# A change to a kernel

A Trainium2 kernel in raw Bass. Each change is traced through the code before it is run; then its result is given, and at the end why.

## The inputs

From the reference program:

~~~python
D_MODEL = 1024
BATCH = 1
SEQ = 256
DEPTH = 2
GRID_W = 64
CTX_LEN = 256
HEAD_DIM = 64
BRANCH_WIDTH = D_MODEL // 2
N_BRANCH = 4
DIFF_HEADS = BRANCH_WIDTH // (2 * HEAD_DIM)
NA_HEADS = BRANCH_WIDTH // HEAD_DIM
NA_KH = 8
NA_KW = 16
GQA_Q_HEADS = BRANCH_WIDTH // HEAD_DIM
GQA_KV_HEADS = 2
SWA_Q_HEADS = BRANCH_WIDTH // HEAD_DIM
SWA_KV_HEADS = 2
SWA_WINDOW = 128
Q_BLOCK = 128
D_FF = ((8 * D_MODEL // 3 + 255) // 256) * 256
FFN_RES_WEIGHT = 0.5
ROPE_THETA = 10000.0
NORM_EPS = 1e-6
N_MOD = 9
kernel_name = "hybrid_gated_branch_dit_block"
_drawn_inputs = setup_inputs
def setup_inputs(seed: int = 0) -> dict:
    key = jax.random.key(seed)
    ks = jax.random.split(key, 20)
    _, in_width = _segments()
    f32 = jnp.float32
    def w(k, shape, fan_in, mult=1.0):
        return jax.random.normal(k, shape, f32) * (mult * fan_in ** -0.5)
    def gain(k, shape):
        return 1.0 + 0.05 * jax.random.normal(k, shape, f32)
    return {
        "x": jax.random.normal(ks[0], (BATCH, SEQ, D_MODEL), f32),
        "c": jax.random.normal(ks[1], (BATCH, D_MODEL), f32),
        "ctx": jax.random.normal(ks[2], (BATCH, CTX_LEN, D_MODEL), f32),
        "c_ctx": jax.random.normal(ks[3], (D_MODEL,), f32),
        "w_mod": w(ks[4], (DEPTH, D_MODEL, N_MOD * D_MODEL), D_MODEL, 0.5),
        "b_mod": 0.02 * jax.random.normal(ks[5], (DEPTH, N_MOD * D_MODEL), f32),
        "norm_gain": gain(ks[6], (DEPTH, 6, D_MODEL)),
        "ffn_w_gate": w(ks[7], (DEPTH, 2, D_MODEL, D_FF), D_MODEL),
        "ffn_w_up": w(ks[8], (DEPTH, 2, D_MODEL, D_FF), D_MODEL),
        "ffn_w_down": w(ks[9], (DEPTH, 2, D_FF, D_MODEL), D_FF),
        "w_in": w(ks[10], (DEPTH, D_MODEL, in_width), D_MODEL),
        "w_branch": w(ks[11], (DEPTH, N_BRANCH, BRANCH_WIDTH, D_MODEL), BRANCH_WIDTH),
        "w_out": w(ks[12], (DEPTH, D_MODEL, D_MODEL), D_MODEL),
        "diff_lambda": 0.1 * jax.random.normal(ks[13], (DEPTH, 4, HEAD_DIM), f32),
        "diff_subln": gain(ks[14], (DEPTH, 2 * HEAD_DIM)),
        "na_bias": 0.1 * jax.random.normal(ks[15], (DEPTH, NA_HEADS, 2 * NA_KH - 1, 2 * NA_KW - 1), f32),
        "qk_norm": gain(ks[16], (DEPTH, 2, HEAD_DIM)),
        "sink": 0.5 * jax.random.normal(ks[17], (DEPTH, SWA_Q_HEADS), f32),
    }
def setup_inputs(seed=0):
    import zlib
    import numpy as np
    out = dict(_drawn_inputs(seed))
    spreads = {}
    factors = {'diff_lambda': 4.549,
     'diff_subln': 2.866,
     'na_bias': 32.311,
     'qk_norm': 8.0,
     'sink': 63.607}
    for name, (base, spread) in spreads.items():
        noise = np.random.default_rng([zlib.crc32(name.encode()), seed]).standard_normal(out[name].shape)
        drawn = base * np.exp(spread * noise) if base else spread * noise
        out[name] = jnp.asarray(drawn.astype(out[name].dtype))
    for name, factor in factors.items():
        out[name] = (out[name] * factor).astype(out[name].dtype)
    return out
~~~

## The kernel

This version passes the check below. Parts that the changes do not touch are left out, as marked.

~~~python
import math
from contextlib import ExitStack
import numpy as np
import concourse.bass as bass
from concourse import mybir
F32 = mybir.dt.float32
F32R = mybir.dt.float32r
ALU = mybir.AluOpType
ACT = mybir.ActivationFunctionType
AX = mybir.AxisListType
P = 128
D = 1024
DEPTH = 2
S_X = 256
S_C = 256
S_ALL = S_X + S_C
GRID_W = 64
HD = 64
KT = D // P
BW = D // 2
BT = BW // P
# ... lines 22 to 28 left out
SCALE = HD ** -0.5
MASKED = -1e30
UNIT = 8 * P
SLOTS = 4
AHEAD = 2
DOWN_K = (6, 5, 6, 5)
# ... lines 35 to 40 stand in the diff
for _name, _w in (("c", KT * 2), ("b_mod", DEPTH * MODT * 2), ("gain", DEPTH * 6 * KT), ("lam", DEPTH * 4 * HD),
                  ("subln", DEPTH), ("qk_gain", DEPTH * 2), ("sink", DEPTH * 8), ("cos", S_X), ("sin", S_X),
                  ("ident", P), ("pairs", P), ("mask", 2 * 2 * P)):
# ... lines 44 to 52 left out
    at, starts = 0, {}
# ... lines 54 to 68 left out
        self.sem, self.base = sem, base
    def at(self, k):
        return self.base + k
# ... lines 72 to 74 left out
    def new(self, name, total):
        if name not in self.sems:
            self.sems[name] = self.ctx.enter_context(self.nc.semaphore(name))
            self.counts[name] = 0
        s = Signal(self.sems[name], self.counts[name])
        self.counts[name] += total
        return s
def past(k):
    return not isinstance(k, int) or k > 0
# ... lines 84 to 90 left out
def build(nc, tokens, small, weights, w_mod, na_rows, h_kept, out, stop=None):
    STARTS, N_UNITS = unit_starts()
    with ExitStack() as ctx:
# ... lines 94 to 96 left out
        def place(name, shape, dt, at):
            return nc.alloc_sbuf_tensor_at(name, [P] + shape, dt, offset=start + at)
        KB = 1024
        at = 0
# ... lines 101 to 104 left out
        u_high = place("u_high", [KT, S_ALL], F32R, at)
        u_low = place("u_low", [KT, S_ALL], F32R, at + 16 * KB)
# ... lines 107 to 115 left out
        sq = place("sq", [2, S_ALL], F32, at); at += 4 * KB
        rstd = place("rstd", [2, S_ALL], F32, at)
        ssq = place("ssq", [S_ALL], F32, at + 2 * KB)
        na_bias = place("na_bias", [2, 2, S_X], F32, at); at += 4 * KB
        tmp = place("tmp", [2, S_ALL], F32, at); at += 4 * KB
        ones = place("ones", [P], F32, at); at += 512
        stat = place("stat", [2, 6, 2], F32, at); at += 96
        lam = place("lam", [DEPTH, 8], F32, at); at += DEPTH * 32
        eps = place("eps", [2], F32, at); at += 32
# ... lines 125 to 127 left out
        proj = place("proj", [12, S_ALL], F32, big - 16 * KB)
        at_mix = big + 8 * KB
        q_high = place("q_high", [BT, S_ALL], F32R, at_mix)
        q_low = place("q_low", [BT, S_ALL], F32R, at_mix + 8 * KB)
        k_high = place("k_high", [BT, S_ALL], F32R, at_mix + 16 * KB)
        k_low = place("k_low", [BT, S_ALL], F32R, at_mix + 24 * KB)
        v_high = place("v_high", [4, BW], F32R, at_mix + 32 * KB)
# ... lines 135 to 140 stand in the diff
        gate = place("gate", [KT, S_ALL], F32, at_mix + 64 * KB)
        acc = place("acc", [KT, S_ALL], F32, acc_at)
        silu_g = place("silu_g", [2, S_ALL], F32, acc_at)
# ... lines 144 to 146 left out
        ps = ctx.enter_context(nc.psum_tensor("ps", [P, 8, 512], F32))
        def sm(name, layer=0, n=1):
            a, w = SMALL[name]
            w //= n
            return smalls[:, a + layer * w:a + (layer + 1) * w]
# ... lines 152 to 155 left out
        pairs = sm("pairs")
        gain_of = [smv("gain", l, DEPTH, "p (a k) -> p a k", a=6) for l in range(DEPTH)]
        b_mod = smv("b_mod", pattern="p (t s) -> p t s", s=2)
        signals = Signals(nc, ctx)
# ... lines 160 to 166 left out
        bias_landed = [signals.new(f"bias_landed{i}", 0) for i in range(2)]
        h_saved = signals.new("h_saved", 0)
        h_back = signals.new("h_back", 0)
        def fetch(sp, n, width, j):
            if not isinstance(n, int) or n >= SLOTS:
                sp.wait_ge(used.sem, n - SLOTS + 1)
            src = weights[n, :, 0:width] if isinstance(n, int) else weights[bass.ds(n, 1), :, 0:width].rearrange("a p w -> (a p) w")
            sp.dma_start(raw[j][:, 0:width // P].rearrange("p a b -> p (a b)"), src).then_inc(landed[j].sem, 16)
        def split_high(act, n, n0, width=8):
            s = n0 % SLOTS
            act.wait_ge(landed[s].sem, (n0 // SLOTS + 1) * 16 + (n - n0) * (16 // SLOTS))
            act.activation(w_high[:, s, 0:width], raw[s][:, 0:width], ACT.Copy).then_inc(high_made.sem, 1)
        def split_low(dve, n, n0, width=8):
            dve.wait_ge(high_made.sem, n + 1)
# ... lines 181 to 187 stand in the diff
                for a, (w, x) in enumerate(terms):
                    if before:
# ... lines 190 to 200 stand in the diff
        mod_landed = [signals.new(f"mod_landed{i}", 0) for i in range(2)]
        mod_used = signals.new("mod_used", 0)
        mod_added = signals.new("mod_added", 0)
# ... lines 204 to 211 left out
        def mod_unit(pe, q, q0, w, c, half, behind):
            if c == 0 and (not isinstance(q, int) or q >= 2 * behind):
                pe.wait_ge(mod_added.sem, q - behind)
            for k in range(KT):
                done = pe.matmul(ps[:, 4 + half, 2 * c:2 * c + 2], w[:, k], silu_c[:, k], start=k == 0, stop=k == KT - 1)
# ... lines 217 to 225 left out
        stages = []
# ... lines 227 to 266 left out
        class Norm(Stage):
# ... lines 268 to 277 left out
            def scalar(self, act):
                T = self.T
                for k in range(KT):
                    if self.h_ready:
                        act.wait_ge(self.h_ready.sem, self.h_ready.at(k + 1))
                    if past(k - 1):
                        act.wait_ge(self.summed.sem, self.summed.at(k - 1))
                    act.activation(sq[:, k % 2, 0:T], h[:, k, 0:T], ACT.Square).then_inc(self.squared.sem, 1)
                make_rstd(act, self.summed, KT, self.rstd_steps, ps[:, 7, 0:T], rstd[:, 0, 0:T], 1.0 / D)
                for k in range(KT):
                    act.wait_ge(self.scaled.sem, self.scaled.at(k + 1))
                    for s, a, b in segments(T):
                        i = act.activation(u_high[:, k, a:b], tmp[:, k % 2, a:b], ACT.Identity,
# ... lines 291 to 296 stand in the diff
                        pe.wait_ge(ones_set.sem, ones_set.at(1))
                    pe.matmul(ps[:, 7, 0:self.T], ones[:, :], sq[:, k % 2, 0:self.T], start=k == 0, stop=k == KT - 1)\
                        .then_inc(self.summed.sem, 1)
            def vector(self, dve):
# ... lines 301 to 307 left out
                def scale(k):
# ... lines 309 to 324 left out
        def make_rstd(act, source, count, steps, total, into, scale, step=0):
            act.wait_ge(source.sem, source.at(count))
            act.activation(into, total, ACT.Ln, scale=scale, bias=eps[:, 0:1]).then_inc(steps.sem, 1)
            act.wait_ge(steps.sem, steps.at(step + 1))
            act.activation(into, into, ACT.Exp, scale=-0.5).then_inc(steps.sem, 1)
# ... lines 330 to 470 left out
        class Residual(Stage):
# ... lines 472 to 483 left out
            def vector(self, dve):
# ... lines 485 to 503 left out
                for k in range(KT):
# ... lines 505 to 507 left out
                    dve.tensor_tensor(h[:, k, 0:self.T], h[:, k, 0:self.T], tmp[:, k % 2, 0:self.T], ALU.add).then_inc(self.h_ready.sem, 1)
        class Branch(Stage):
            def __init__(self, layer, index, T, norm, before):
                self.l, self.index, self.b, self.T, self.norm, self.before = layer, index, BRANCHES[index], T, norm, before
                b = self.b
                self.nk = N_K[b]
                self.tiles = BT + 2 * self.nk
                self.roped, self.normed = b != "B", b == "C"
# ... lines 516 to 524 stand in the diff
                if follows:
# ... lines 526 to 534 stand in the diff
                else:
                    self.staged, self.staged_at = before.taken, len(before.window)
                self.taken = signals.new("product_taken", len(self.window))
# ... lines 538 to 556 left out
                self.probs = signals.new("probs_ready", J)
                self.flipped = signals.new("probs_turned", J)
                self.pt_high = signals.new("probs_high_made", J)
# ... lines 560 to 574 stand in the diff
                if b in "BD":
# ... lines 576 to 593 stand in the diff
                def four(i, base):
                    for c in range(4):
                        n = n1 + base + c
                        if past(4 * i + base + c - 1):
                            pe.wait_ge(self.projected.sem, self.projected.at(4 * i + base + c - 1))
                        w = W[base + c]
                        product(pe, n + 4 * i, n, [(ps[:, 6 + c % 2, 0:w], [(k, k) for k in range(KT)])],
                                lambda k: u_high[:, k, 0:w], lambda k: u_low[:, k, 0:w],
# ... lines 602 to 618 stand in the diff
                if c >= 2:
                    pe.wait_ge(self.merged.sem, self.merged.at(2 * c - 2))
# ... lines 621 to 623 left out
            def tensor(self, pe):
                b, T, J = self.b, self.T, self.J
                if not self.before:
                    self.first_projections(pe)
                else:
                    pe.wait_ge(self.before.y_ready.sem, self.before.y_ready.at(self.before.y_count))
                pe.wait_ge(self.staged.sem, self.staged.at(self.staged_at))
                for tt in range(4):
# ... lines 632 to 650 stand in the diff
                    pe.wait_ge(self.before.merged.sem, self.before.merged.at(KT))
                def scores(j):
                    t, q, key, nkeys = self.steps[j]
# ... lines 654 to 656 left out
                    for s in range(2):
                        rows = slice(s * HD, (s + 1) * HD)
# ... lines 659 to 670 left out
                def mix(j):
                    t, q, key, nkeys = self.steps[j]
# ... lines 673 to 679 stand in the diff
                        for a, (c, vv, pp) in enumerate(terms):
                            m = pe.matmul(ps[:, 4 + j % 2, s * P:(s + 1) * P], vv[:, key // P + c, vt * P:(vt + 1) * P],
# ... lines 682 to 721 stand in the diff
                    act.wait_ge(self.head_summed.sem, self.head_summed.at(i - 1))
                act.activation(sq[:, i % 2, 0:W], proj[:, slot, 0:W], ACT.Square).then_inc(self.head_squared.sem, 1)
            def high_of_qk(self, act, i):
                slot, W, hi, lo = self.prep[i]
                if self.roped:
                    act.wait_ge(self.turned.sem, self.turned.at(i + 1))
                act.activation(hi[:, 0:W], proj[:, slot, 0:W], ACT.Copy).then_inc(self.part_high.sem, 1)
            def scalar(self, act):
                b, T, J = self.b, self.T, self.J
                if not self.before:
                    n1 = STARTS[self.l, "Aproj"]
                    W = [T] * BT + [S_ALL] * 2 * self.nk
                    act.wait_ge(h_saved.sem, h_saved.at(16 * (self.l + 1)))
                    def four(i, base):
                        for c in range(4):
# ... lines 737 to 739 left out
                            slot = 4 * i + base + c
# ... lines 741 to 746 left out
                for tt in range(4):
                    act.wait_ge(self.v_turned.sem, self.v_turned.at(tt + 1))
# ... lines 749 to 764 stand in the diff
                    for i in items:
                        self.high_of_qk(act, i)
                def exps(j):
# ... lines 768 to 774 left out
                    for s in range(2):
                        e = act.activation(prob[:, j % 2, s, 0:nkeys], ps[:, s, 0:nkeys], ACT.Exp,
                                           bias=stat[:, j % 2, 1, s:s + 1], scale=SCALE, accum_out=stat[:, j % 2, 2, s:s + 1])
                    e.then_inc(self.expd.sem, 1)
                def high_of_probs(j):
                    nkeys, ns = self.steps[j][3], 1 if b == "A" else 2
                    act.wait_ge(self.flipped.sem, self.flipped.at(j + 1))
                    if past(j):
                        act.wait_ge(self.mixed.sem, self.mixed.at(j))
                    act.activation(pt_high[:, 0:ns, 0:nkeys], ps[:, 2:2 + ns, 0:nkeys], ACT.Copy).then_inc(self.pt_high.sem, 1)
                def high_of_out(j):
# ... lines 786 to 847 stand in the diff
                dve.wait_ge(used.sem, self.n_mix + c + 1)
                for r in range(2):
                    m = 2 * c + r
                    z = ps[:, b0 + r, 0:T]
                    if self.index == 0:
                        dve.scalar_tensor_tensor(out=acc[:, m, 0:T], in0=gate[:, m, 0:T], scalar=1.0, in1=z,
                                                 op0=ALU.add, op1=ALU.mult).then_inc(self.merged.sem, 1)
# ... lines 855 to 861 left out
            def vector(self, dve):
                b, T, J = self.b, self.T, self.J
# ... lines 864 to 869 left out
                dve.wait_ge(self.staged.sem, self.staged.at(self.staged_at))
                for tt in range(4):
# ... lines 872 to 910 stand in the diff
                    dve.wait_ge(self.maxed.sem, self.maxed.at(j + 1))
                    if b == "D":
                        sink = smv("sink", self.l, DEPTH, "p (t s) -> p t s", s=2)[:, t]
                        dve.scalar_tensor_tensor(out=stat[:, j % 2, 5], in0=stat[:, j % 2, 0], scalar=SCALE, in1=sink,
                                                 op0=ALU.mult, op1=ALU.max).then_inc(self.sums.sem, 1)
                        dve.wait_ge(self.sums.sem, self.sums.at(3 * j + 1))
                        dve.tensor_tensor(stat[:, j % 2, 3], sink, stat[:, j % 2, 5], ALU.subtract).then_inc(self.sunk.sem, 1)
                        dve.tensor_scalar(stat[:, j % 2, 1], stat[:, j % 2, 5], -1.0, None, ALU.mult).then_inc(self.shifted.sem, 1)
                    else:
                        dve.tensor_scalar(stat[:, j % 2, 1], stat[:, j % 2, 0], -SCALE, None, ALU.mult).then_inc(self.shifted.sem, 1)
                def scale_probs(j):
                    nkeys = self.steps[j][3]
                    st = stat[:, j % 2]
                    total = st[:, 2]
# ... lines 925 to 937 left out
                    else:
                        dve.reciprocal(st[:, 3], total).then_inc(self.sums.sem, 1 if b == "D" else 3)
                        dve.wait_ge(self.sums.sem, self.sums.at(3 * j + 3))
# ... lines 941 to 943 left out
                def low_of_probs(j):
                    nkeys, ns = self.steps[j][3], 1 if b == "A" else 2
                    dve.wait_ge(self.pt_high.sem, self.pt_high.at(j + 1))
                    dve.tensor_tensor(pt_low[:, 0:ns, 0:nkeys], ps[:, 2:2 + ns, 0:nkeys], pt_high[:, 0:ns, 0:nkeys], ALU.subtract)\
                        .then_inc(self.pt_low.sem, 1)
# ... lines 949 to 988 stand in the diff
            def pool(self, pool):
                if not self.before:
                    pool.wait_ge(self.norm.ready.sem, self.norm.ready.at(KT))
                    pool.dma_start(h_kept, h[:, :, :]).then_inc(h_saved.sem, 16)
                if self.roped:
                    for i, (slot, W, hi, lo) in enumerate(self.prep):
                        x = proj[:, slot, 0:S_X]
                        pool.wait_ge(self.shuffled.sem, self.shuffled.at(i + 1))
                        pool.tensor_tensor(x, x, sm("cos"), ALU.mult).then_inc(self.cosined.sem, 1)
# ... lines 998 to 1057 left out
        h_ready = None
# ... lines 1059 to 1120 left out
        def _(act):
# ... lines 1122 to 1127 left out
        def _(dve):
# ... lines 1129 to 1131 left out
            for st in stages:
                st.vector(dve)
        @block.tensor
# ... lines 1135 to 1140 stand in the diff
    widths = [("a_q", BW), ("a_k", BW), ("a_v", BW), ("b_q", BW), ("b_k", BW), ("b_v", BW),
              ("c_q", BW), ("c_k", P), ("c_v", P), ("d_q", BW), ("d_k", P), ("d_v", P)] + [(f"gate{i}", D) for i in range(4)]
    seg, at = {}, 0
# ... lines 1144 to 1155 left out
    _, total = unit_starts()
    weights = np.zeros((total, P, UNIT), f)
# ... lines 1158 to 1206 left out
    cos, sin = np.cos(ang), np.sin(ang)
    row = np.arange(P) % HD
    part, half, fr = row // 32, row % 32 // 16, row % 16
# ... lines 1210 to 1217 left out
    rows = S_X // GRID_W
# ... lines 1219 to 1227 left out
def kernel(**inputs):
# ... lines 1229 to 1232 left out
    for name, v in lay_out(inputs).items():
        v = np.ascontiguousarray(v, dtype=np.float32)
        arrays[f"in_{name}"] = v
        args.append(nc.dram_tensor(f"in_{name}", v.shape, F32, kind="ExternalInput").ap())
    args.append(nc.dram_tensor("h_kept", (P, KT, S_ALL), F32, kind="Internal").ap())
    args.append(nc.dram_tensor("out_tokens", (P, KT, S_X), F32, kind="ExternalOutput").ap())
# ... lines 1239 to 1242 left out
~~~

## The check

Each version is built for the chip and then run in the instruction-level simulator with its race detector on. The run must end, and the outputs must be finite and agree with the reference within bounds. A version can fail by a data race, a semaphore race, a deadlock, NaN or inf, wrong values, a read of memory that it has not written, or a refusal by the build. The simulator fills memory that was never written with NaN and refuses most reads of bytes that still belong to an earlier tile.

## Change 1, to the kernel above

~~~diff
--- before.py
+++ after.py
@@ -35,6 +35,8 @@
 DOWN_WIDTH = max(DOWN_K) * P
 MOD_FIRST = 2 * KT
 BRANCHES = "ABCD"
+AHEAD_OF = {True: (4, 2, 3, 2), False: (4, 3, 4, 3)}
+BEHIND_OF = (2, 1, 1, 1)
 N_K = {"A": BT, "B": BT, "C": 1, "D": 1}
 SMALL = {}
 _at = 0
@@ -135,6 +137,8 @@
         v_low = place("v_low", [4, BW], F32R, at_mix + 40 * KB)
         a_high = place("a_high", [KT, S_ALL], F32R, at_mix + 16 * KB)
         a_low = place("a_low", [KT, S_ALL], F32R, at_mix + 32 * KB)
+        o_a = place("o_a", [BT, S_ALL], F32, at_mix)
+        head_rstd = place("head_rstd", [4, S_ALL], F32, at_mix + 48 * KB)
         pt_high = place("pt_high", [2, 4 * P], F32R, at_mix + 48 * KB)
         pt_low = place("pt_low", [2, 4 * P], F32R, at_mix + 52 * KB)
         prob = place("prob", [2, 2, S_ALL], F32, at_mix + 56 * KB)
@@ -181,7 +185,7 @@
             s = n0 % SLOTS
             dve.tensor_tensor(w_low[s][:, 0:width], raw[s][:, 0:width],
                               w_high[:, s, 0:width], ALU.subtract).then_inc(low_made.sem, 1)
-        def product(pe, n, n0, outs, x_high, x_low, first=True, last=True, before=None):
+        def product_high(pe, n, n0, outs, x_high, x_low, first=True, before=None):
             s = n0 % SLOTS
             pe.wait_ge(high_made.sem, n + 1)
             for o, terms in outs:
@@ -190,11 +194,16 @@
                         before(x)
                     pe.matmul(o, w_high[:, s, w], x_high(x), start=first and a == 0, stop=False)
                     pe.matmul(o, w_high[:, s, w], x_low(x), start=False, stop=False)
+        def product_low(pe, n, n0, outs, x_high, last=True):
+            s = n0 % SLOTS
             pe.wait_ge(low_made.sem, n + 1)
             for o, terms in outs:
                 for a, (w, x) in enumerate(terms):
                     done = pe.matmul(o, w_low[s][:, w], x_high(x), start=False, stop=last and a == len(terms) - 1)
             done.then_inc(used.sem, 1)
+        def product(pe, n, n0, outs, x_high, x_low, first=True, last=True, before=None):
+            product_high(pe, n, n0, outs, x_high, x_low, first, before)
+            product_low(pe, n, n0, outs, x_high, last)
         def split_next(act_or_dve, f, n, n0, width=8):
             if n0 + AHEAD < N_UNITS:
                 f(act_or_dve, n + AHEAD, n0 + AHEAD, width)
@@ -291,6 +300,9 @@
                                            bias=mod[:, self.shift + k, s:s + 1])
                     i.then_inc(self.high.sem, 1)
             def tensor(self, pe):
+                if self.h_ready:
+                    self.sums(pe)
+            def sums(self, pe):
                 for k in range(KT):
                     pe.wait_ge(self.squared.sem, self.squared.at(k + 1))
                     if self.l == 0 and self.j == 0 and k == 0:
@@ -516,9 +528,11 @@
                 self.prep = [(BT + i, S_ALL, k_high[:, i], k_low[:, i]) for i in range(self.nk)]
                 self.prep += [(i, T, q_high[:, i], q_low[:, i]) for i in range(BT)]
                 n = len(self.prep)
-                self.steps = [(t, q, 0, S_ALL) for t in range(BT) for q in (0, P)]
-                if T > S_X:
-                    self.steps += [(t, q, S_X, S_C) for t in range(BT) for q in (S_X, S_X + P)]
+                self.steps = []
+                for t in range(BT):
+                    self.steps += [(t, q, 0, S_ALL) for q in (0, P)]
+                    if T > S_X:
+                        self.steps += [(t, q, S_X, S_C) for q in (S_X, S_X + P)]
                 J = self.J = len(self.steps)
                 follows = BRANCHES[index + 1] if index + 1 < len(BRANCHES) else None
                 self.window = [("gate", m, T) for m in range(KT)]
@@ -526,9 +540,19 @@
                     self.window += [("proj", t, T if t < BT else S_ALL) for t in range(BT + 2 * N_K[follows])]
                 self.n_window = STARTS[layer, b + "window"]
                 self.n_mix = STARTS[layer, b + "mix"]
-                self.ahead = (2 if T > S_X else 4) if before else 4
-                rest = len(self.window) - self.ahead
-                self.share = [(self.ahead + rest * j // J, self.ahead + rest * (j + 1) // J) for j in range(J)]
+                self.ahead = AHEAD_OF[T > S_X][index]
+                self.behind = BEHIND_OF[index]
+                weights = [2]
+                for _, _, key, _ in self.steps:
+                    weights += [3, 3] if key == 0 else [2, 2]
+                parts = [(w, part) for w in range(self.ahead, len(self.window) - self.behind) for part in ("high", "low")]
+                self.points, total, done, upto = [], sum(weights), 0, 0
+                for weight in weights:
+                    upto += weight
+                    end = len(parts) * upto // total
+                    self.points.append(parts[done:end])
+                    done = end
+                self.points.append([(w, part) for w in range(len(self.window) - self.behind, len(self.window)) for part in ("high", "low")])
                 if not before:
                     self.projected = signals.new("projected", self.tiles)
                     self.staged, self.staged_at = self.projected, self.tiles
@@ -560,15 +584,15 @@
                 self.pt_low = signals.new("probs_low_made", J)
                 self.mixed = signals.new("values_mixed", J)
                 self.o_high = signals.new("branch_high_made", J)
-                self.o_low = signals.new("branch_low_made", J)
+                self.o_low = signals.new("branch_low_made", J if b != "A" else 0)
                 sub = BT if b == "A" else 0
-                self.sub_joined = signals.new("sub_joined", sub)
                 self.sub_squared = signals.new("sub_squared", sub)
                 self.sub_summed = signals.new("sub_summed", sub)
                 self.sub_rstd = signals.new("sub_rstd", 2 * sub)
                 self.sub_scaled = signals.new("sub_scaled", sub)
                 self.sub_high = signals.new("sub_high_made", sub)
                 self.sub_low = signals.new("sub_low_made", sub)
+                self.o_done = self.o_high if b == "A" else self.o_low
                 self.y_ready, self.y_count = (self.sub_low, BT) if b == "A" else (self.o_low, J)
                 self.gated = signals.new("branch_gated", KT if index else 0)
                 self.merged = signals.new("branch_merged", KT)
@@ -576,18 +600,24 @@
                     self.masked = signals.new("scores_biased" if b == "B" else "scores_masked", 8)
             def carriers(self):
                 keys, queries = list(range(self.nk)), list(range(self.nk, len(self.prep)))
-                out = []
+                out, rotated = [], keys + queries if self.roped else []
                 if self.before:
                     for c in range(BT):
-                        mine = [i for i in keys if (i + BT - self.nk) == c]
-                        out.append(("mix", c, mine))
-                    keys = []
+                        turn = [i for i in rotated if min(i, BT - 1) == c] if self.b == "D" else []
+                        out.append(("mix", c, turn, [] if self.normed else [i for i in keys if i + BT - self.nk == c]))
+                    if not self.normed:
+                        keys = []
+                    if self.b == "D":
+                        rotated = []
                 items = keys + queries
+                n = self.ahead - (self.b == "C")
                 for g in range(self.ahead):
-                    out.append(("gate", g, items[len(items) * g // self.ahead:len(items) * (g + 1) // self.ahead]))
+                    turn = rotated[4 * g:4 * g + 4]
+                    h = g - (self.b == "C")
+                    out.append(("gate", g, turn, items[len(items) * h // n:len(items) * (h + 1) // n] if h >= 0 else []))
                 return out
             def head_items(self, c):
-                return [i for i in range(len(self.prep)) if self.normed and min(i // 2, BT - 1) == c]
+                return [i for i in range(len(self.prep)) if self.normed and i // 2 == c]
             def first_projections(self, pe):
                 W = [self.T] * BT + [S_ALL] * 2 * self.nk
                 n1 = STARTS[self.l, "Aproj"]
@@ -602,17 +632,23 @@
                                 before=(lambda k: pe.wait_ge(self.norm.ready.sem, self.norm.ready.at(k + 1))) if base + c == 0 else None)
                 four(0, 0)
                 repeat(pe, 2, lambda i: four(i, BT))
-            def window_unit(self, pe, w):
+            def window_part(self, pe, w, part):
                 kind, t, W = self.window[w]
                 n = self.n_window + w
+                outs = [(ps[:, 6 + w % 2, 0:W], [(k, k) for k in range(KT)])]
+                if part == "low":
+                    product_low(pe, n, n, outs, lambda k: u_high[:, k, 0:W])
+                    return
                 if w >= 2:
                     pe.wait_ge(self.taken.sem, self.taken.at(w - 1))
                 elif self.before:
                     pe.wait_ge(self.before.merged.sem, self.before.merged.at(6))
                 else:
                     pe.wait_ge(self.projected.sem, self.projected.at(self.tiles))
-                product(pe, n, n, [(ps[:, 6 + w % 2, 0:W], [(k, k) for k in range(KT)])],
-                        lambda k: u_high[:, k, 0:W], lambda k: u_low[:, k, 0:W])
+                product_high(pe, n, n, outs, lambda k: u_high[:, k, 0:W], lambda k: u_low[:, k, 0:W])
+            def window_parts(self, pe, point):
+                for w, part in self.points[point]:
+                    self.window_part(pe, w, part)
             def mix_unit(self, pe, c):
                 if c == 0:
                     pe.wait_ge(self.taken.sem, self.taken.at(len(self.window)))
@@ -632,19 +668,20 @@
                     for c in range(self.nk):
                         v = pe.transpose(ps[:, tt, c * P:(c + 1) * P], proj[:, BT + self.nk + c, tt * P:(tt + 1) * P], ident)
                     v.then_inc(self.v_turned.sem, 1)
-                for kind, c, _ in self.carriers():
+                for kind, c, _, _ in self.carriers():
                     if kind == "gate":
-                        self.window_unit(pe, c)
+                        self.window_part(pe, c, "high")
+                        self.window_part(pe, c, "low")
                         continue
                     self.before.mix_unit(pe, c)
                     for i in self.head_items(c):
                         pe.wait_ge(self.head_squared.sem, self.head_squared.at(i + 1))
-                        if i < 2:
+                        if i < 4:
                             pe.wait_ge(self.v_low.sem, self.v_low.at(i + 1))
                         else:
-                            pe.wait_ge(self.head_rstd.sem, self.head_rstd.at(2 * (i - 2) + 2))
+                            pe.wait_ge(self.head_rstd.sem, self.head_rstd.at(i - 3))
                         W = self.prep[i][1]
-                        pe.matmul(ps[:, i % 2, 0:W], pairs, sq[:, i % 2, 0:W], start=True, stop=True).then_inc(self.head_summed.sem, 1)
+                        pe.matmul(ps[:, i % 4, 0:W], pairs, sq[:, i % 2, 0:W], start=True, stop=True).then_inc(self.head_summed.sem, 1)
                 pe.wait_ge(self.part_low.sem, self.part_low.at(len(self.prep)))
                 pe.wait_ge(self.v_low.sem, self.v_low.at(4))
                 if self.before:
@@ -673,7 +710,7 @@
                     vt = t if self.nk == BT else 0
                     pe.wait_ge(self.pt_low.sem, self.pt_low.at(j + 1))
                     if past(j - 1):
-                        pe.wait_ge(self.o_low.sem, self.o_low.at(j - 1))
+                        pe.wait_ge(self.o_done.sem, self.o_done.at(j - 1))
                     for s in range(1 if b == "A" else 2):
                         terms = [(c, vv, pp) for c in range(nkeys // P)
                                  for vv, pp in ((v_high, pt_high), (v_high, pt_low), (v_low, pt_high))]
@@ -682,40 +719,52 @@
                                           pp[:, s, c * P:(c + 1) * P], start=a == 0, stop=a == len(terms) - 1)
                     m.then_inc(self.mixed.sem, 1)
                 scores(0)
+                self.window_parts(pe, 0)
                 for j in range(J):
-                    a, z = self.share[j]
-                    half = (a + z + 1) // 2
                     if j + 1 < J:
                         scores(j + 1)
-                    for w in range(a, half):
-                        self.window_unit(pe, w)
+                    self.window_parts(pe, 1 + 2 * j)
                     flip(j)
                     if j:
                         mix(j - 1)
-                    for w in range(half, z):
-                        self.window_unit(pe, w)
+                    self.window_parts(pe, 2 + 2 * j)
                 mix(J - 1)
+                self.window_parts(pe, 2 * J + 1)
                 if b == "A":
                     for t in range(BT):
                         pe.wait_ge(self.sub_squared.sem, self.sub_squared.at(t + 1))
-                        if past(t - 1):
-                            pe.wait_ge(self.sub_rstd.sem, self.sub_rstd.at(2 * (t - 2) + 2))
-                        pe.matmul(ps[:, t % 2, 0:T], ones[:, :], sq[:, t % 2, 0:T], start=True, stop=True).then_inc(self.sub_summed.sem, 1)
+                        pe.matmul(ps[:, t, 0:T], ones[:, :], sq[:, t % 2, 0:T], start=True, stop=True).then_inc(self.sub_summed.sem, 1)
+            def window_splits(self, eng, f, point):
+                for w, part in self.points[point]:
+                    if part == "high":
+                        split_next(eng, f, self.n_window + w, self.n_window + w)
+            def window_results(self, act, point):
+                for w, part in self.points[point]:
+                    if part == "high":
+                        split_next(act, split_high, self.n_window + w, self.n_window + w)
+                    else:
+                        self.window_taken(act, w)
             def window_taken(self, act, w):
                 kind, t, W = self.window[w]
                 n = self.n_window + w
-                split_next(act, split_high, n, n)
                 act.wait_ge(used.sem, n + 1)
                 if kind == "gate":
                     i = act.activation(gate[:, t, 0:W], ps[:, 6 + w % 2, 0:W], ACT.Tanh, scale=0.5)
                 else:
                     i = act.activation(proj[:, t, 0:W], ps[:, 6 + w % 2, 0:W], ACT.Copy)
                 i.then_inc(self.taken.sem, 1)
-            def head_norm(self, act, i):
-                W = self.prep[i][1]
-                if past(i - 1):
-                    act.wait_ge(self.head_normed.sem, self.head_normed.at(i - 1))
-                make_rstd(act, self.head_summed, i + 1, self.head_rstd, ps[:, i % 2, 0:W], rstd[:, i % 2, 0:W], 1.0 / HD, 2 * i)
+            def heads_rstd(self, act):
+                n = len(self.prep)
+                for i in range(n):
+                    act.wait_ge(self.head_summed.sem, self.head_summed.at(i + 1))
+                    W = self.prep[i][1]
+                    act.activation(self.rstd_of(i)[:, 0:W], ps[:, i % 4, 0:W], ACT.Ln, scale=1.0 / HD, bias=eps[:, 0:1]).then_inc(self.head_rstd.sem, 1)
+                for i in range(n):
+                    act.wait_ge(self.head_rstd.sem, self.head_rstd.at(i + 1))
+                    r = self.rstd_of(i)[:, 0:self.prep[i][1]]
+                    act.activation(r, r, ACT.Exp, scale=-0.5).then_inc(self.head_rstd.sem, 1)
+            def rstd_of(self, i):
+                return head_rstd[:, i] if i < 4 else rstd[:, 0]
             def head_square(self, act, i):
                 slot, W, _, _ = self.prep[i]
                 if past(i - 1):
@@ -749,16 +798,16 @@
                     act.activation(v_high[:, tt, 0:self.nk * P], ps[:, tt, 0:self.nk * P], ACT.Copy).then_inc(self.v_high.sem, 1)
                 for i in self.head_items(0):
                     self.head_square(act, i)
-                for kind, c, items in self.carriers():
+                for kind, c, _, items in self.carriers():
                     if kind == "mix":
                         n = self.before.n_mix + c
                         split_next(act, split_high, n, n)
-                        for i in self.head_items(c):
-                            self.head_norm(act, i)
-                        if c + 1 < BT:
-                            for i in self.head_items(c + 1):
-                                self.head_square(act, i)
+                        for i in self.head_items(c + 1):
+                            self.head_square(act, i)
+                        if self.normed and c == 2:
+                            self.heads_rstd(act)
                     else:
+                        split_next(act, split_high, self.n_window + c, self.n_window + c)
                         if c == 0 and self.before:
                             act.wait_ge(self.before.merged.sem, self.before.merged.at(KT))
                         self.window_taken(act, c)
@@ -786,62 +835,64 @@
                     t, q, _, _ = self.steps[j]
                     act.wait_ge(self.mixed.sem, self.mixed.at(j + 1))
                     if b == "A":
-                        o = act.activation(q_high[:, t, q:q + P], ps[:, 4 + j % 2, 0:P], ACT.Copy)
+                        o = act.activation(o_a[:, t, q:q + P], ps[:, 4 + j % 2, 0:P], ACT.Copy)
                     else:
                         for s in range(2):
                             rows = slice(s * HD, (s + 1) * HD)
                             o = act.activation(q_high[rows, t, q:q + P], ps[rows, 4 + j % 2, s * P:(s + 1) * P], ACT.Copy)
                     o.then_inc(self.o_high.sem, 1)
                 exps(0)
+                self.window_results(act, 0)
                 for j in range(J):
-                    a, z = self.share[j]
-                    half = (a + z + 1) // 2
                     if j + 1 < J:
                         exps(j + 1)
-                    for w in range(a, half):
-                        self.window_taken(act, w)
+                    self.window_results(act, 1 + 2 * j)
+                    high_of_probs(j)
                     if j:
                         high_of_out(j - 1)
-                    high_of_probs(j)
-                    for w in range(half, z):
-                        self.window_taken(act, w)
+                    self.window_results(act, 2 + 2 * j)
                 high_of_out(J - 1)
+                self.window_results(act, 2 * J + 1)
                 if b == "A":
+                    act.wait_ge(self.o_high.sem, self.o_high.at(J))
                     for t in range(BT):
-                        act.wait_ge(self.sub_joined.sem, self.sub_joined.at(t + 1))
                         if past(t - 1):
                             act.wait_ge(self.sub_summed.sem, self.sub_summed.at(t - 1))
-                        act.activation(sq[:, t % 2, 0:T], prob[:, t // 2, t % 2, 0:T], ACT.Square).then_inc(self.sub_squared.sem, 1)
-                        if t:
-                            self.sub_norm(act, t - 1)
-                    self.sub_norm(act, BT - 1)
+                        act.activation(sq[:, t % 2, 0:T], o_a[:, t, 0:T], ACT.Square).then_inc(self.sub_squared.sem, 1)
                     for t in range(BT):
-                        act.wait_ge(self.sub_scaled.sem, self.sub_scaled.at(t + 1))
+                        act.wait_ge(self.sub_summed.sem, self.sub_summed.at(t + 1))
+                        act.activation(head_rstd[:, t, 0:T], ps[:, t, 0:T], ACT.Ln, scale=1.0 / P, bias=eps[:, 0:1]).then_inc(self.sub_rstd.sem, 1)
+                    for t in range(BT):
+                        act.wait_ge(self.sub_rstd.sem, self.sub_rstd.at(t + 1))
+                        act.activation(head_rstd[:, t, 0:T], head_rstd[:, t, 0:T], ACT.Exp, scale=-0.5).then_inc(self.sub_rstd.sem, 1)
+                    act.wait_ge(self.sub_scaled.sem, self.sub_scaled.at(BT))
+                    for t in range(BT):
                         act.activation(q_high[:, t, 0:T], prob[:, t // 2, t % 2, 0:T], ACT.Copy).then_inc(self.sub_high.sem, 1)
-            def sub_norm(self, act, t):
-                if past(t - 1):
-                    act.wait_ge(self.sub_scaled.sem, self.sub_scaled.at(t - 1))
-                make_rstd(act, self.sub_summed, t + 1, self.sub_rstd, ps[:, t % 2, 0:self.T], rstd[:, t % 2, 0:self.T], 1.0 / P, 2 * t)
-            def rope(self, dve, i):
-                slot = self.prep[i][0]
-                x, r = proj[:, slot, 0:S_X], sq[:, i % 4 // 2, i % 2 * S_X:(i % 2 + 1) * S_X]
-                if past(i - 3):
-                    dve.wait_ge(self.turned.sem, self.turned.at(i - 3))
-                dve.stream_shuffle(r, x, [(p + 16) % 32 for p in range(32)]).then_inc(self.shuffled.sem, 1)
-                dve.wait_ge(self.shuffled.sem, self.shuffled.at(i + 1))
-                dve.tensor_tensor(r, r, sm("sin"), ALU.mult).then_inc(self.sined.sem, 1)
-                dve.wait_ge(self.cosined.sem, self.cosined.at(i + 1))
-                dve.wait_ge(self.sined.sem, self.sined.at(i + 1))
-                dve.tensor_tensor(x, x, r, ALU.add).then_inc(self.turned.sem, 1)
+            def ropes(self, dve, items):
+                def buffer(i):
+                    return sq[:, i % 4 // 2, i % 2 * S_X:(i % 2 + 1) * S_X]
+                for i in items:
+                    if past(i - 3):
+                        dve.wait_ge(self.turned.sem, self.turned.at(i - 3))
+                    dve.stream_shuffle(buffer(i), proj[:, self.prep[i][0], 0:S_X], [(p + 16) % 32 for p in range(32)])\
+                        .then_inc(self.shuffled.sem, 1)
+                for i in items:
+                    dve.wait_ge(self.shuffled.sem, self.shuffled.at(i + 1))
+                    dve.tensor_tensor(buffer(i), buffer(i), sm("sin"), ALU.mult).then_inc(self.sined.sem, 1)
+                for i in items:
+                    x = proj[:, self.prep[i][0], 0:S_X]
+                    dve.wait_ge(self.cosined.sem, self.cosined.at(i + 1))
+                    dve.wait_ge(self.sined.sem, self.sined.at(i + 1))
+                    dve.tensor_tensor(x, x, buffer(i), ALU.add).then_inc(self.turned.sem, 1)
             def low_of_qk(self, dve, i):
                 slot, W, hi, lo = self.prep[i]
                 dve.wait_ge(self.part_high.sem, self.part_high.at(i + 1))
                 dve.tensor_tensor(lo[:, 0:W], proj[:, slot, 0:W], hi[:, 0:W], ALU.subtract).then_inc(self.part_low.sem, 1)
             def head_scale(self, dve, i):
                 slot, W, _, _ = self.prep[i]
-                dve.wait_ge(self.head_rstd.sem, self.head_rstd.at(2 * i + 2))
+                dve.wait_ge(self.head_rstd.sem, self.head_rstd.at(len(self.prep) + i + 1))
                 g = smv("qk_gain", self.l, DEPTH)[:, (1 if slot >= BT else 0):(2 if slot >= BT else 1)]
-                dve.scalar_tensor_tensor(out=proj[:, slot, 0:W], in0=proj[:, slot, 0:W], scalar=g, in1=rstd[:, i % 2, 0:W],
+                dve.scalar_tensor_tensor(out=proj[:, slot, 0:W], in0=proj[:, slot, 0:W], scalar=g, in1=self.rstd_of(i)[:, 0:W],
                                          op0=ALU.mult, op1=ALU.mult).then_inc(self.head_normed.sem, 1)
             def merge(self, dve, c):
                 b0, T = 6 - 2 * (c % 2), self.T
@@ -872,39 +923,38 @@
                     dve.wait_ge(self.v_high.sem, self.v_high.at(tt + 1))
                     w = self.nk * P
                     dve.tensor_tensor(v_low[:, tt, 0:w], ps[:, tt, 0:w], v_high[:, tt, 0:w], ALU.subtract).then_inc(self.v_low.sem, 1)
-                heads_scaled = False
-                for kind, c, items in self.carriers():
+                for kind, c, turn, items in self.carriers():
                     if kind == "mix":
                         n = self.before.n_mix + c
                         split_next(dve, split_low, n, n)
-                        for i in self.head_items(c):
-                            self.head_scale(dve, i)
                         self.before.merge(dve, c)
+                        if self.normed and c == BT - 1:
+                            for i in range(len(self.prep)):
+                                self.head_scale(dve, i)
                     else:
                         n = self.n_window + c
                         split_next(dve, split_low, n, n)
-                    if items and self.normed and not heads_scaled:
-                        dve.wait_ge(self.head_normed.sem, self.head_normed.at(len(self.prep)))
-                        heads_scaled = True
+                        if self.normed and c == 0:
+                            dve.wait_ge(self.head_normed.sem, self.head_normed.at(len(self.prep)))
+                    self.ropes(dve, turn)
                     for i in items:
-                        if self.roped:
-                            self.rope(dve, i)
                         self.low_of_qk(dve, i)
                 def row_max(j):
                     t, q, key, nkeys = self.steps[j]
+                    f = sum(step[2] == 0 for step in self.steps[:j])
                     both = ps[:, 0:2]
                     dve.wait_ge(self.scored.sem, self.scored.at(j + 1))
                     if b == "B" and key == 0:
-                        n = self.l * 8 + j
-                        dve.wait_ge(bias_landed[j % 2].sem, 16 * (n // 2 + 1))
-                        dve.scalar_tensor_tensor(out=both[:, :, 0:S_X], in0=na_bias[:, j % 2], scalar=1.0 / SCALE,
+                        n = self.l * 8 + f
+                        dve.wait_ge(bias_landed[f % 2].sem, 16 * (n // 2 + 1))
+                        dve.scalar_tensor_tensor(out=both[:, :, 0:S_X], in0=na_bias[:, f % 2], scalar=1.0 / SCALE,
                                                  in1=both[:, :, 0:S_X], op0=ALU.mult, op1=ALU.add).then_inc(self.masked.sem, 1)
-                        dve.wait_ge(self.masked.sem, self.masked.at(j + 1))
+                        dve.wait_ge(self.masked.sem, self.masked.at(f + 1))
                     if b == "D" and key == 0:
                         a = P - q
                         m = smv("mask", pattern="p (i s k) -> p i s k", i=2, s=2)[:, q // P]
                         dve.tensor_tensor(both[:, :, a:a + P], both[:, :, a:a + P], m, ALU.add).then_inc(self.masked.sem, 1)
-                        dve.wait_ge(self.masked.sem, self.masked.at(j + 1))
+                        dve.wait_ge(self.masked.sem, self.masked.at(f + 1))
                     if past(j - 1):
                         dve.wait_ge(self.probs.sem, self.probs.at(j - 1))
                     dve.tensor_reduce(stat[:, j % 2, 0], both[:, :, 0:nkeys], AX.X, ALU.max).then_inc(self.maxed.sem, 1)
@@ -949,40 +999,32 @@
                 def low_of_out(j):
                     t, q, _, _ = self.steps[j]
                     dve.wait_ge(self.o_high.sem, self.o_high.at(j + 1))
-                    if b == "A":
-                        o = dve.tensor_tensor(q_low[:, t, q:q + P], ps[:, 4 + j % 2, 0:P], q_high[:, t, q:q + P], ALU.subtract)
-                    else:
-                        for s in range(2):
-                            rows = slice(s * HD, (s + 1) * HD)
-                            o = dve.tensor_tensor(q_low[rows, t, q:q + P], ps[rows, 4 + j % 2, s * P:(s + 1) * P],
-                                                  q_high[rows, t, q:q + P], ALU.subtract)
+                    for s in range(2):
+                        rows = slice(s * HD, (s + 1) * HD)
+                        o = dve.tensor_tensor(q_low[rows, t, q:q + P], ps[rows, 4 + j % 2, s * P:(s + 1) * P],
+                                              q_high[rows, t, q:q + P], ALU.subtract)
                     o.then_inc(self.o_low.sem, 1)
-                def splits(first, last):
-                    for w in range(first, last):
-                        split_next(dve, split_low, self.n_window + w, self.n_window + w)
                 row_max(0)
+                self.window_splits(dve, split_low, 0)
                 scale_probs(0)
                 for j in range(J):
-                    a, z = self.share[j]
-                    half = (a + z + 1) // 2
                     if j + 1 < J:
                         row_max(j + 1)
-                    splits(a, half)
+                    self.window_splits(dve, split_low, 1 + 2 * j)
                     if j + 1 < J:
                         scale_probs(j + 1)
-                    if j:
+                    low_of_probs(j)
+                    if j and b != "A":
                         low_of_out(j - 1)
-                    low_of_probs(j)
-                    splits(half, z)
-                low_of_out(J - 1)
+                    self.window_splits(dve, split_low, 2 + 2 * j)
+                if b != "A":
+                    low_of_out(J - 1)
+                self.window_splits(dve, split_low, 2 * J + 1)
                 if b == "A":
-                    dve.wait_ge(self.o_low.sem, self.o_low.at(J))
                     for t in range(BT):
-                        dve.tensor_tensor(prob[:, t // 2, t % 2, 0:T], q_high[:, t, 0:T], q_low[:, t, 0:T], ALU.add).then_inc(self.sub_joined.sem, 1)
-                    for t in range(BT):
-                        dve.wait_ge(self.sub_rstd.sem, self.sub_rstd.at(2 * t + 2))
-                        dve.scalar_tensor_tensor(out=prob[:, t // 2, t % 2, 0:T], in0=prob[:, t // 2, t % 2, 0:T], scalar=lam[:, self.l, 6:7],
-                                                 in1=rstd[:, t % 2, 0:T], op0=ALU.mult, op1=ALU.mult).then_inc(self.sub_scaled.sem, 1)
+                        dve.wait_ge(self.sub_rstd.sem, self.sub_rstd.at(BT + t + 1))
+                        dve.scalar_tensor_tensor(out=prob[:, t // 2, t % 2, 0:T], in0=o_a[:, t, 0:T], scalar=lam[:, self.l, 6:7],
+                                                 in1=head_rstd[:, t, 0:T], op0=ALU.mult, op1=ALU.mult).then_inc(self.sub_scaled.sem, 1)
                     for t in range(BT):
                         dve.wait_ge(self.sub_high.sem, self.sub_high.at(t + 1))
                         dve.tensor_tensor(q_low[:, t, 0:T], prob[:, t // 2, t % 2, 0:T], q_high[:, t, 0:T], ALU.subtract).then_inc(self.sub_low.sem, 1)
@@ -1135,6 +1177,7 @@
         def _(pe):
             pe.wait_ge(ones_set.sem, ones_set.at(2))
             pe.wait_ge(loaded.sem, loaded.at(32))
+            stages[1].sums(pe)
             for st in stages:
                 st.tensor(pe)
 def segments_of_w_in():
~~~

### Trace

1. Hunks, in order.
- `AHEAD_OF`, `BEHIND_OF`: new schedule constants.
- `o_a` at `at_mix` (8 KiB) and `head_rstd` at +48 KiB (8 KiB).
- `product` is cut into `product_high` and `product_low`.
- `Norm.tensor` may skip `sums`; `stages[1].sums(pe)` is issued before all stages.
- `steps` becomes interleaved per `t`; `share` becomes `points`.
- `o_low` is 0 long for A, `sub_joined` goes, `o_done` is new.
- `carriers` gains `turn`; `head_items` becomes `i // 2 == c`.
- Head sums use banks `i % 4`; sub sums use banks 0 to 3.
- ACT gets `heads_rstd`, window results, and a swap of `high_of_probs` and `high_of_out`.
- DVE gets `ropes`, `head_scale` at c = 3, `f` indices, and a swapped `low_of_out`.

2. Placement. `head_rstd` covers +48 to +56 KiB, exactly `pt_high` plus `pt_low`; `v_low` ends at +48 and `prob` starts at +56. `o_a` covers `q_high`. No new bytes are claimed, so only lifetimes matter.

3. Window points. For J = 16 `weights` has 33 entries, indices 0 to 32, and the appended list is 33 = 2J+1. The last `end` is `len(parts)*total//total`, so all parts are issued. A has 20 window units; ahead 4 and behind 2 leave 14 units, 28 parts. D has 8 units; 2 and 1 leave 5. The local name `weights` lives only in `__init__`.

4. Can splitting a product let another group into its bank? The parts run w high, w low, w+1 high. Unit w uses bank 6 + w%2, while scores use 0 and 1, flips 2 and 3, mixes 4 and 5. The skill's PSUM page limits a start flag's clearing to its own bank and quadrants, so the open sum survives. High w waits `taken.at(w - 1)`, that is unit w-2 evacuated.

5. Does any point deadlock? PE high w needs `high_made` n+1, produced by ACT at high w-2; low w needs `low_made` n+1, produced by DVE at high w-2. The fetch of n+2 needs `used` n-1, reached at low w-2. ACT's `window_taken` waits `used` n+1, issued by PE at the same point. Every dependency is at the same or an earlier point.

6. Swapped ACT order, j = 5. `high_of_probs(5)` waits `flipped.at(6)` and `mixed.at(5)`. PE issues flip(5), then mix(4), which waits `pt_low.at(5)` and `o_done.at(3)`; `high_of_out(2)` was issued one iteration earlier than that of 3. For j = 1, mix(0) has no `o_done` wait. DVE `low_of_probs(5)` waits `pt_high.at(6)`, so it cannot overwrite `pt_low` before mix(4) completes. `low_of_out(4)` follows, with `o_high.at(5)` coming after `high_of_probs(5)` on ACT. No cycle.

7. Interleaved steps. Is a query block overwritten before its score? Block (t,q) appears in one step only, and `high_of_out(j)` waits `mixed.at(j + 1)`, which follows that step's scores. For B in layer 0 the steps with key 0 are j = 0,1,4,5,8,9,12,13, giving f = 0 to 7 in the old t,q order. `bias_landed[f % 2]`, `na_bias[:, f % 2]` and `masked.at(f + 1)` all follow f. D's mask uses the same count. The bias DMA lines are left out; their eight-entry order is unchanged.

8. A's tail. ACT writes `o_a`, waits `o_high.at(J)`, then squares. Sum t writes bank t. Are the old readers of banks 0 to 3 finished? `o_high` J follows `mixed` J, which follows `pt_low` J, the last reader of flips, and all exps. ACT's `head_rstd` write comes after `sub_summed`, hence after the last mix read `pt_high` and `pt_low`. Ln increments `sub_rstd` 1 to 4, Exp waits `at(t+1)` and makes 5 to 8; DVE waits `at(BT+t+1)`. ACT overwrites the alias `q_high` only after `sub_scaled.at(BT)`, so all DVE reads of `o_a` are done. `mix` no longer needs `o_low`, as ACT is A's only reader of banks 4 and 5.

9. C's heads, five items. `head_items`: c=0 gives 0,1; c=1 gives 2,3; c=2 gives 4. Squares 0,1 precede the loop, 2,3 are at c=0, 4 is at c=1; square i waits `head_summed.at(i-1)`, which protects `sq[:, i % 2]`. Sums 0 to 3 wait `v_low.at(i+1)`, so bank i's v readers are done. Sum 4 takes bank 0 after `head_rstd.at(1)`, ACT's first Ln.

10. Is there a circular wait at c=2? ACT enters `heads_rstd` with sums 0 to 3 on the way, does Ln 0, then PE's sum 4 goes after `mix_unit(2)`, which waits `merged.at(2)` from merge(0). DVE reaches merge(3) without any head wait, then scales on `head_rstd.at(6)` to `at(10)`. `head_rstd` has the signal total in a left-out line; the old code made 2 per item, 10, and so does the new. It closes.

11. Item 4 uses `rstd[:, 0]`, an alias of `na_bias`. B's readers of `na_bias` precede C on DVE. C previously wrote `rstd` too, and A's tail now stops using it. The gate of the next layer's bias DMA is left out; nothing printed tightens its need.

12. Ropes. A turns 0–3 at g=0 and 4–7 at g=1; items are two per gate, always turned first. C turns 0–3, 4, and its items are [], [0,1], [2,3,4] with ahead 3. D turns 0, 1, 2, then 3 and 4 during mixes; key item 0 comes at c=3. The four quarter buffers are distinct, and shuffle 4 waits `turned.at(1)`. Pool multiplies by cosine only after `shuffled.at(i + 1)`. For C, DVE first waits `head_normed.at(5)`, and `head_rstd.at(10)` implies PE has read `sq`. D's proj tiles are staged before its mixes begin. Merge's left-out lines touch an unprinted scratch, but a D rope already used `sq` between merges on the same DVE queue.

13. Gates. ACT now splits before waiting `merged.at(KT)`; the write to `gate` still follows that wait. PE's w=0 waits `merged.at(6)`, which frees banks 6 and 7.

14. Early sums. `stages[1].sums` writes bank 7 while the modulation uses banks 4 and 5. It needs `squared` from ACT. Whether ACT's stage 0 waits for PE modulation work is in left-out lines. The printed `mod_added` and `mod_unit` show no ACT step between matmuls, and no printed line gives a cycle. A first Norm without `h_ready` skips its own sums, so `summed` is counted once.

15. Weighing. No printed place fails. The riskiest new access is `head_rstd` over `pt_high`/`pt_low`, closed by `sub_summed` after `o_high.at(J)` in A and by `turned` before the next `pt_high` write in C. The residual doubt is the hoisted sum against unseen ACT lines. The forecast is a pass.

Verdict before the run: it passes the check (chance of passing: 80 in 100).

### Result

The version passed the check.

## Why change 1 passed

A near version deadlocked:

~~~text
DeadlockException: Deadlock detected!
simulate(): machine quiescent with 16 timeline(s) still parked — deadlock:
  Core 0: DVE waits for PL, PL waits for DVE.
  The program has branches, so an instruction said to be still to come may never run.
  Core 0: DVE is stuck at I-4749 (EventSemaphore, just before kernel.py:886): rope_cosine (Sem153) is 8 and must be >= 9. PL I-810 (TensorTensor, kernel.py:1039) would add 1, but comes 6 instructions after I-798, where PL is stuck; 27 more instructions would add to it.
  Core 0: PL is stuck at I-798 (DMACopy, kernel.py:1045): scores_biased (Sem178) is 0 and must be >= 1. DVE I-4800 (TensorScalarPtr, kernel
~~~

From that version to this one:

~~~diff
--- before.py
+++ after.py
@@ -601,5 +601,5 @@
             def carriers(self):
                 keys, queries = list(range(self.nk)), list(range(self.nk, len(self.prep)))
-                out, rotated = [], keys + queries
+                out, rotated = [], keys + queries if self.roped else []
                 if self.before:
                     for c in range(BT):
~~~

The easiest place to break was the rotation of branch B. The change takes rotation out of the per-item loop, where `if self.roped:` guarded `self.rope(dve, i)`, and calls `self.ropes(dve, turn)` with no guard. `ropes` waits on `cosined`, and the Pool adds to it only under `if self.roped:`, while `self.roped` is `b != "B"`. B is kept right by one expression, `keys + queries if self.roped else []`, which makes every `turn` of B empty.

The near version lacks that condition. A's eight items had brought `rope_cosine` to 8, and DVE then waited for 9. The Pool issues no cosine multiply for B. It had gone on to a DMA that waits for `scores_biased` to reach 1. The message places the TensorTensor that would add to `rope_cosine` behind that DMA; it is likely C's first. It names a DVE instruction of B as the one the DMA waits for, and that follows the stuck rotation. So each engine waits for the other.

The rule, that a wait needs an increment not itself held behind that wait, comes from the code and the message. For A, C and D the list is filled and the Pool does one multiply per item of `prep`, so the counts agree.

On a chip. No chip run of this version is shown, and a pass in the simulator leaves that open.

The trace in hindsight. The forecast was right, but no step tested the place that the near version breaks. Step 12 walks the turns of A, C and D and leaves out B, the one branch where Pool adds no cosine; step 1 lists `turn` without its condition. Step 12 also says "a D rope already used `sq` between merges". That is false: before the change D's only key had i + BT - nk = 0 + 4 - 1 = 3, so its rope came after merge(3), the last one. D ropes between merges are new. Steps 7, 10, 11 and 14 rested partly on left-out lines, as did the merge scratch in step 12. The result settles these for the simulator, the early sum included. The counts in steps 3, 5, 6, 8, 9 and 10 hold on recount.

To carry over. When a guarded per-item call becomes a batched call over a list, check for each branch that the list is empty wherever the other engine skips the matching increments.
